# A change to a kernel

A Trainium2 kernel in Tile. Each change is traced through the code before it is run; then its result is given, and at the end why.

## The inputs

From the reference program:

~~~python
D_MODEL = 1024
BATCH = 1
SEQ = 512
DEPTH = 2
BLOCK = 128
HEAD_DIM = 64
N_HEADS_FOX = 16
N_HEADS_DIL = 16
WIDTH_FOX = N_HEADS_FOX * HEAD_DIM
WIDTH_DIL = N_HEADS_DIL * HEAD_DIM
DIL_PATTERNS = ((128, 1), (512, 4), (2048, 16))
N_HEADS_RET = 4
RET_QK_DIM = 256
RET_V_DIM = 512
RET_CHUNK = 128
ROT_BASE = 10000.0
EPS = 1e-6
NEG = -1e30
N_EVEN = (DEPTH + 1) // 2
N_ODD = DEPTH // 2
EVEN_IN = 4 * WIDTH_FOX + N_HEADS_FOX + 4 * WIDTH_DIL
EVEN_MIX = WIDTH_FOX + WIDTH_DIL
ODD_IN = 2 * N_HEADS_RET * RET_QK_DIM + 2 * N_HEADS_RET * RET_V_DIM
ODD_MIX = N_HEADS_RET * RET_V_DIM
kernel_name = "hybrid_fox_dilated_retention_trunk"
f32 = jnp.float32
_drawn_inputs = setup_inputs
def setup_inputs(seed: int = 0) -> dict:
    key = jax.random.key(seed)
    ks = jax.random.split(key, 12)
    x = jax.random.normal(ks[0], (BATCH, SEQ, D_MODEL), f32)
    even_norm = 1.0 + 0.02 * jax.random.normal(ks[1], (N_EVEN, D_MODEL), f32)
    even_w_in = jax.random.normal(ks[2], (N_EVEN, D_MODEL, EVEN_IN), f32) * D_MODEL ** -0.5
    even_b_f = jax.random.uniform(ks[3], (N_EVEN, N_HEADS_FOX), f32, 1.0, 5.0)
    even_w_out = jax.random.normal(ks[4], (N_EVEN, EVEN_MIX, D_MODEL), f32) * EVEN_MIX ** -0.5
    odd_norm = 1.0 + 0.02 * jax.random.normal(ks[5], (N_ODD, D_MODEL), f32)
    odd_w_in = jax.random.normal(ks[6], (N_ODD, D_MODEL, ODD_IN), f32) * D_MODEL ** -0.5
    odd_w_out = jax.random.normal(ks[7], (N_ODD, ODD_MIX, D_MODEL), f32) * ODD_MIX ** -0.5
    final_norm = 1.0 + 0.02 * jax.random.normal(ks[8], (D_MODEL,), f32)
    return {"x": x, "even_norm": even_norm, "even_w_in": even_w_in, "even_b_f": even_b_f,
            "even_w_out": even_w_out, "odd_norm": odd_norm, "odd_w_in": odd_w_in,
            "odd_w_out": odd_w_out, "final_norm": final_norm}
def setup_inputs(seed=0):
    import zlib
    import numpy as np
    out = dict(_drawn_inputs(seed))
    spreads = {}
    factors = {'even_norm': 6.559,
     'final_norm': 8.992,
     'odd_norm': 8.0,
     'odd_w_in': 2.768,
     'odd_w_out': 2.772}
    for name, (base, spread) in spreads.items():
        noise = np.random.default_rng([zlib.crc32(name.encode()), seed]).standard_normal(out[name].shape)
        drawn = base * np.exp(spread * noise) if base else spread * noise
        out[name] = __import__('jax').numpy.asarray(drawn.astype(out[name].dtype))
    for name, factor in factors.items():
        out[name] = (out[name] * factor).astype(out[name].dtype)
    return out
~~~

## The kernel

This version passes the check below. Lines that stand in the diff are not repeated here, as marked.

~~~python
from contextlib import ExitStack
import numpy as np
import concourse.bass as bass
from concourse import mybir
from concourse._compat import with_exitstack
F32 = mybir.dt.float32
F32R = mybir.dt.float32r
AF = mybir.ActivationFunctionType
ALU = mybir.AluOpType
PSUM = bass.MemoryType.PSUM
P = 128
S = 512
D = 1024
KT = D // P
NT = S // P
EPS = 1e-6
MASKED = 1e30
OFF = (0, 128, 384, 768)
OFFT = (0, 512, 896, 1152)
TRI = 1280
def _tables():
    p = np.arange(P)[:, None]
    g = np.arange(S)[None, :]
    ident = np.eye(P, dtype=np.float32)
    d = p - g + 384
    mult = ((d >= 0) & (d <= 128)).astype(np.int64)
    mult += (d >= 0) & (d % 4 == 0)
    mult += (d >= 0) & (d % 16 == 0)
    dil = np.where(mult > 0, -np.log(np.maximum(mult, 1).astype(np.float64)), MASKED).astype(np.float32)
    causal = np.where(np.arange(P)[None, :] <= p, 0.0, MASKED).astype(np.float32)
    half = 128
    inv = (np.float32(1.0) / (np.float32(10000.0) ** np.linspace(0.0, 1.0, half, dtype=np.float32))).astype(np.float32)
    ang = (np.arange(S, dtype=np.float32)[None, :] * inv[:, None]).astype(np.float32)
    rot = np.stack([np.cos(ang.astype(np.float64)), np.sin(ang.astype(np.float64))], axis=1).astype(np.float32)
    lg = np.log1p(-np.power(np.float32(2.0), np.float32(-5.0) - np.arange(4, dtype=np.float32))).astype(np.float32)
    rel = (g - p).astype(np.float64)
    dec = np.where(rel[:, None, :] >= 0,
                   np.exp(lg.astype(np.float64)[None, :, None] * np.maximum(rel, 0.0)[:, None, :]),
                   0.0) / 16.0
    return {"ident": ident, "dil": dil, "causal": causal, "rot": rot, "dec": dec.astype(np.float32)}
@with_exitstack
def trunk(ctx: ExitStack, tc, x, even_norm, even_w_in, even_b_f, even_w_out,
          odd_norm, odd_w_in, odd_w_out, final_norm, ident_d, dil_d, causal_d, rot_d, dec_d, out):
    nc = tc.nc
    pe, act, dve, pool = nc.tensor, nc.scalar, nc.vector, nc.gpsimd
    dma = nc.sync.dma_start
    keep = ctx.enter_context(tc.tile_pool(name="keep", bufs=1))
    wp = ctx.enter_context(tc.tile_pool(name="wp", bufs=3))
    sm = ctx.enter_context(tc.tile_pool(name="sm", bufs=4))
    pp = ctx.enter_context(tc.tile_pool(name="pp", bufs=3, space=PSUM))
    ps_s = ctx.enter_context(tc.tile_pool(name="ps_s", bufs=2, space=PSUM))
    ps_t = ctx.enter_context(tc.tile_pool(name="ps_t", bufs=2, space=PSUM))
    ps_o = ctx.enter_context(tc.tile_pool(name="ps_o", bufs=1, space=PSUM))
    def r32(ap):
        return ap.bitcast(F32)
    xres = keep.tile([P, NT, D], F32, name="xres")
    xT = keep.tile([P, 2, KT, S], F32R, name="xT")
    xsrc = x[0].rearrange("(t p) d -> p t d", p=P)
    for t in range(NT):
# ... lines 60 to 79 stand in the diff
            dve.tensor_tensor(lo, src, r32(hi), ALU.subtract)
# ... lines 81 to 87 stand in the diff
            for k in range(4):
                kt = 4 * q + k
# ... lines 90 to 148 stand in the diff
    with ExitStack() as l0:
        cst = l0.enter_context(tc.tile_pool(name="cst0", bufs=1))
        qp = l0.enter_context(tc.tile_pool(name="qp", bufs=5))
        gp = l0.enter_context(tc.tile_pool(name="gp", bufs=2))
        ap_ = l0.enter_context(tc.tile_pool(name="ap", bufs=4))
        dil = cst.tile([P, S], F32, name="dil")
        dma(out=dil, in_=dil_d)
        causal = cst.tile([P, P], F32, name="causal")
        dma(out=causal, in_=causal_d)
        bf = cst.tile([16, 1], F32, name="bf")
        dma(out=bf, in_=even_b_f.rearrange("o h -> h o"))
        c_th = cst.tile([P, NT, 16], F32, name="c_th")
# ... lines 161 to 167 stand in the diff
            l = cst.tile([P, KT, 16], F32R, name="fwl")
            split(h, l, raw)
# ... lines 170 to 176 stand in the diff
                pe.transpose(zt[:, t, :], z[:, t * P:(t + 1) * P], ident[0:16, 0:16])
            def tl(n):
                return cst.tile([P, NT * 16], F32, tag=n, name=n)
            zz = tl("f_z")
            dve.tensor_copy(zz, zt.rearrange("p t h -> p (t h)"))
            nz = tl("f_nz")
            dve.tensor_scalar(nz, zz, -1.0, None, ALU.mult)
            na = tl("f_na")
            dve.tensor_tensor(na, zz, nz, ALU.min)
            e = tl("f_e")
            act.activation(e, na, AF.Exp)
            den = tl("f_den")
            dve.tensor_scalar(den, e, 2.0, None, ALU.add)
            rec = tl("f_rec")
            dve.reciprocal(rec, den)
            s = tl("f_s")
            dve.tensor_tensor(s, e, rec, ALU.mult)
            s2 = tl("f_s2")
            dve.tensor_tensor(s2, s, s, ALU.mult)
            pol = tl("f_pol")
            dve.tensor_scalar(pol, s2, 1.0 / 21.0, None, ALU.mult)
            for n in (19, 17, 15, 13, 11, 9, 7, 5, 3):
                dve.scalar_tensor_tensor(pol, pol, 1.0 / n, s2, ALU.add, ALU.mult)
            dve.scalar_tensor_tensor(pol, pol, 1.0, s, ALU.add, ALU.mult)
            mz = tl("f_mz")
            dve.tensor_scalar(mz, zz, 0.0, None, ALU.min)
            lf = tl("f_lf")
            dve.scalar_tensor_tensor(lf, pol, -2.0, mz, ALU.mult, ALU.add)
# ... lines 205 to 213 stand in the diff
            for t in range(NT):
# ... lines 215 to 223 stand in the diff
                dma(out=r32(qb[64:128, :, :]), in_=r32(qa[64:128, :, :]))
                dma(out=r32(qb[0:64, 0, :]), in_=r32(qa[64:128, 1, :]))
# ... lines 226 to 333 stand in the diff
        ap1 = l1.enter_context(tc.tile_pool(name="ap1", bufs=2))
        rot = cst.tile([P, 2, S], F32, name="rot")
        dma(out=rot, in_=rot_d)
# ... lines 337 to 411 stand in the diff
    import numpy as _np
    import concourse.bacc as _bacc
    import concourse.tile as _tile
    from concourse import mybir as _mybir
    from concourse.bass_utils import run_bass_kernel_spmd as _run
    nc = _bacc.Bacc("TRN2", target_bir_lowering=False, num_devices=1)
    arrays, args = {}, []
    named = [(name, _np.ascontiguousarray(inputs[name])) for name in _INS] + list(_tables().items())
    for name, a in named:
        arrays[f"in_{name}_dram"] = a
        args.append(nc.dram_tensor(f"in_{name}_dram", a.shape, _mybir.dt.from_np(a.dtype), kind="ExternalInput").ap())
    for i, (shape, dtype) in enumerate(_OUTS):
        dt = _mybir.dt.from_np(_np.dtype(dtype))
        args.append(nc.dram_tensor(f"out_{i}_dram", shape, dt, kind="ExternalOutput").ap())
    with _tile.TileContext(nc) as tc:
        trunk(tc, *args)
    r = _run(nc, [arrays], core_ids=[0])
    got = tuple(r.results[0][f"out_{i}_dram"] for i in range(len(_OUTS)))
    return got[0]
~~~

## The check

Each version is built for the chip and then run in the instruction-level simulator with its race detector on. The run must end, and the outputs must be finite and agree with the reference within bounds. A version can fail by a data race, a semaphore race, a deadlock, NaN or inf, wrong values, a read of memory that it has not written, or a refusal by the build. The simulator fills memory that was never written with NaN and refuses most reads of bytes that still belong to an earlier tile. Tile gives a tile its slot at its first write; tiles of one tag take their slots in the order in which the code first writes them, while other ready work may be reordered; a deadlock over slots is found when the kernel is built. The race detector takes semaphore waits and drains, with what follows from them, as order. Queue order serves between TensorE's matmuls and transposes, except in the row-tile case below; on another engine it does not order a compute instruction's write after an earlier compute instruction's read, whatever the distance. It also counts as data races, when nothing orders them, two engines on one PSUM bank and 32-partition quadrant, reads included; two matmuls from different row tiles of one tiling mode into one bank and quadrant; and two Pool instructions in which different Q7 cores both read or both write the same 16 partitions, the cores being counted from each operand's start partition. A wait on an engine's compute instruction covers its earlier compute instructions. Most reads of SBUF or PSUM bytes last written under another tensor's name are refused, padding included.

## Change 1, to the kernel above

~~~diff
--- before.py
+++ after.py
@@ -60,20 +60,26 @@
         dma(out=xres[:, t, :], in_=xsrc[:, t, :])
     ident = keep.tile([P, P], F32, name="ident")
     dma(out=ident, in_=ident_d)
-    eps = keep.tile([P, 1], F32, name="eps")
-    pool.memset(eps, EPS)
     def norm_gain(g_row):
         g = keep.tile([P, D], F32, tag="gain", name="gain")
         dma(out=g, in_=g_row.partition_broadcast(P))
         return g
+    def rstd_of(v):
+        sd = sm.tile([P, 1], F32, tag="sd", name="sd")
+        act.activation(sd, v, AF.Sqrt)
+        r = sm.tile([P, 1], F32, tag="rs", name="rs")
+        dve.reciprocal(r, sd)
+        e = sm.tile([P, 1], F32, tag="re", name="re")
+        dve.scalar_tensor_tensor(e, r, v, r, ALU.mult, ALU.mult)
+        dve.tensor_scalar(e, e, -0.5, 1.5, ALU.mult, ALU.add)
+        dve.tensor_tensor(r, r, e, ALU.mult)
+        return r
     def rms(t, gain, dst):
         ss = sm.tile([P, 1], F32, tag="ss", name="ss")
         act.activation(dst, xres[:, t, :], AF.Square, accum_out=ss)
-        sd = sm.tile([P, 1], F32, tag="sd", name="sd")
-        act.activation(sd, ss, AF.Sqrt, bias=eps, scale=1.0 / D)
-        rs = sm.tile([P, 1], F32, tag="rs", name="rs")
-        dve.reciprocal(rs, sd)
-        dve.scalar_tensor_tensor(dst, xres[:, t, :], rs, gain, ALU.mult, ALU.mult)
+        v = sm.tile([P, 1], F32, tag="var", name="var")
+        dve.tensor_scalar(v, ss, 1.0 / D, EPS, ALU.mult, ALU.add)
+        dve.scalar_tensor_tensor(dst, xres[:, t, :], rstd_of(v), gain, ALU.mult, ALU.mult)
     def split(hi, lo, src, scale=1.0):
         act.activation(hi, src, AF.Copy, scale=scale)
         if scale == 1.0:
@@ -81,7 +87,7 @@
         else:
             dve.scalar_tensor_tensor(lo, src, scale, r32(hi), ALU.mult, ALU.subtract)
     def norm_transpose(t, gain):
-        xn = sm.tile([P, D], F32, tag="xn", name="xn", bufs=2)
+        xn = wp.tile([P, D], F32, tag="raw", name="xn")
         rms(t, gain, xn)
         for q in range(2):
             ps = ps_t.tile([P, 4, P], F32, tag="t", name="ps_xt")
@@ -90,59 +96,125 @@
                 pe.transpose(ps[:, k, :], xn[:, kt * P:(kt + 1) * P], ident)
             dst = xT[:, :, 4 * q:4 * q + 4, t * P:(t + 1) * P]
             split(dst[:, 0], dst[:, 1], ps)
-    def weights(src, deinterleave=False):
-        kt, n = src.shape[0] // P, src.shape[1]
-        raw = wp.tile([P, kt, n], F32, tag="raw", name="w_raw")
-        dma(out=raw, in_=src.rearrange("(k p) c -> p k c", p=P))
-        h = wp.tile([P, kt, n], F32R, tag="wh", name="w_h")
-        l = wp.tile([P, kt, n], F32R, tag="wl", name="w_l")
-        if deinterleave:
-            r = raw.rearrange("p k (f two) -> p k two f", two=2)
-            h4 = h.rearrange("p k (two f) -> p k two f", two=2)
-            l4 = l.rearrange("p k (two f) -> p k two f", two=2)
-            for e in range(2):
-                split(h4[:, :, e], l4[:, :, e], r[:, :, e])
-        else:
-            split(h, l, raw)
-        return h, l
+    plan, loaded, ready = [], [], []
+    def load_next():
+        if plan:
+            src, de = plan.pop(0)
+            raw = wp.tile([P, src.shape[0] // P, src.shape[1]], F32, tag="raw", name="w_raw")
+            dma(out=raw, in_=src.rearrange("(k p) c -> p k c", p=P))
+            loaded.append((raw, de))
+    def split_next():
+        if loaded:
+            raw, de = loaded.pop(0)
+            shape = list(raw.shape)
+            h = wp.tile(shape, F32R, tag="wh", name="w_h", bufs=4)
+            l = wp.tile(shape, F32R, tag="wl", name="w_l", bufs=4)
+            if de:
+                r = raw.rearrange("p k (f two) -> p k two f", two=2)
+                h4 = h.rearrange("p k (two f) -> p k two f", two=2)
+                l4 = l.rearrange("p k (two f) -> p k two f", two=2)
+                for e in range(2):
+                    split(h4[:, :, e], l4[:, :, e], r[:, :, e])
+            else:
+                split(h, l, raw)
+            ready.append((h, l))
+        load_next()
+    def weights():
+        split_next()
+        return ready.pop(0)
+    MM = 0.216
     def three(ps, ah, al, bh, bl, first, last):
         pe.matmul(ps, lhsT=ah, rhs=bh, start=first, stop=False)
         pe.matmul(ps, lhsT=ah, rhs=bl, start=False, stop=False)
         pe.matmul(ps, lhsT=al, rhs=bh, start=False, stop=last)
-    def proj_features(w, c0, deinterleave=False):
-        ps = [pp.tile([P, S], F32, tag="p", name=f"pf{b}") for b in range(2)]
-        for kc in range(2):
-            h, l = weights(w[kc * 512:(kc + 1) * 512, c0:c0 + 256], deinterleave)
-            for b in range(2):
-                for k in range(4):
-                    kt = kc * 4 + k
-                    cs = slice(b * P, (b + 1) * P)
-                    three(ps[b], h[:, k, cs], l[:, k, cs], xT[:, 0, kt, :], xT[:, 1, kt, :],
-                          kt == 0, kt == KT - 1)
-        return ps
-    def proj_tokens(w, c0):
-        ps = [pp.tile([P, 2, 256], F32, tag="p", name=f"pt{b}") for b in range(2)]
-        for kc in range(2):
-            h, l = weights(w[kc * 512:(kc + 1) * 512, c0:c0 + 256])
-            for t in range(NT):
-                for k in range(4):
-                    kt = kc * 4 + k
-                    ts_ = slice(t * P, (t + 1) * P)
-                    three(ps[t // 2][:, t % 2, :], xT[:, 0, kt, ts_], xT[:, 1, kt, ts_], h[:, k, :], l[:, k, :],
-                          kt == 0 and t % 2 == 0, kt == KT - 1 and t % 2 == 1)
-        return ps
-    def out_proj(yh, yl, w, r0, nk):
-        for cq in range(2):
-            ws = [weights(w[r0 + 256 * i:r0 + 256 * (i + 1), cq * 512:(cq + 1) * 512]) for i in range(nk // 2)]
-            for t in range(NT):
-                ps = pp.tile([P, 512], F32, tag="p", name="po")
-                for k in range(nk):
-                    h, l = ws[k // 2]
-                    ts_ = slice(t * P, (t + 1) * P)
-                    three(ps, yh[:, k, ts_], yl[:, k, ts_], h[:, k % 2, :], l[:, k % 2, :], k == 0, k == nk - 1)
-                xr = xres[:, t, cq * 512:(cq + 1) * 512]
-                dve.tensor_tensor(xr, ps, xr, ALU.add)
-    win = even_w_in[0]
+    def proj_features(w, c0, done, deinterleave=False):
+        chunks = [(w[kc * 512:(kc + 1) * 512, c0:c0 + 256], deinterleave) for kc in range(2)]
+        def work():
+            ps = [pp.tile([P, S], F32, tag="p", name=f"pf{b}") for b in range(2)]
+            for kc in range(2):
+                h, l = weights()
+                for b in range(2):
+                    for k in range(4):
+                        kt = kc * 4 + k
+                        cs = slice(b * P, (b + 1) * P)
+                        three(ps[b], h[:, k, cs], l[:, k, cs], xT[:, 0, kt, :], xT[:, 1, kt, :],
+                              kt == 0, kt == KT - 1)
+                        if kt == KT - 1:
+                            done(b, ps[b])
+                        yield 3 * MM
+        return chunks, work(), 48 * MM
+    def proj_tokens(w, c0, done):
+        chunks = [(w[kc * 512:(kc + 1) * 512, c0:c0 + 256], False) for kc in range(2)]
+        def work():
+            ps = [pp.tile([P, 2, 256], F32, tag="p", name=f"pt{b}") for b in range(2)]
+            for kc in range(2):
+                h, l = weights()
+                for t in range(NT):
+                    for k in range(4):
+                        kt = kc * 4 + k
+                        ts_ = slice(t * P, (t + 1) * P)
+                        three(ps[t // 2][:, t % 2, :], xT[:, 0, kt, ts_], xT[:, 1, kt, ts_], h[:, k, :], l[:, k, :],
+                              kt == 0 and t % 2 == 0, kt == KT - 1 and t % 2 == 1)
+                        if kt == KT - 1 and t % 2 == 1:
+                            done(t // 2, ps[t // 2])
+                        yield 1.5 * MM
+        return chunks, work(), 48 * MM
+    def out_proj(y, w, r0, nk, by_tile=None):
+        nc_ = nk // 2
+        chunks = [(w[r0 + 256 * i:r0 + 256 * (i + 1), cq * 512:(cq + 1) * 512], False)
+                  for cq in range(2) for i in range(nc_)]
+        def one(t, cq, ws):
+            yh, yl = y()
+            ps = pp.tile([P, 512], F32, tag="p", name="po")
+            for k in range(nk):
+                h, l = ws[k // 2]
+                ts_ = slice(t * P, (t + 1) * P)
+                three(ps, yh[:, k, ts_], yl[:, k, ts_], h[:, k % 2, :], l[:, k % 2, :], k == 0, k == nk - 1)
+                if k == nk - 1:
+                    xr = xres[:, t, cq * 512:(cq + 1) * 512]
+                    dve.tensor_tensor(xr, ps, xr, ALU.add)
+                yield 3 * MM
+        def work():
+            if by_tile is None:
+                for cq in range(2):
+                    ws = [weights() for _ in range(nc_)]
+                    for t in range(NT):
+                        yield from one(t, cq, ws)
+            else:
+                ws = [[weights() for _ in range(nc_)] for cq in range(2)]
+                for t in range(NT):
+                    for cq in range(2):
+                        yield from one(t, cq, ws[cq])
+                    by_tile(t)
+        return chunks, work(), 24 * nk * MM
+    def interleave(steps, fillers):
+        total = sum(f[2] for f in fillers)
+        spent, n = 0.0, len(steps)
+        flow = (c for f in fillers for c in f[1])
+        for i, step in enumerate(steps):
+            step()
+            while spent < total * (i + 1) / n - 0.3:
+                c = next(flow, None)
+                if c is None:
+                    break
+                spent += c
+        for _ in flow:
+            pass
+    win, win1 = even_w_in[0], odd_w_in[0]
+    late, R = {}, []
+    for hd in range(4):
+        r = dict(hd=hd)
+        qk = [proj_features(win1, c0 + 256 * hd, lambda b, ps, r=r, n=n: late["rotate"](r, n)(b, ps), True)
+              for n, c0 in (("k", 1024), ("q", 0))]
+        v, g = ([proj_tokens(win1, c0 + 512 * hd + 256 * c, lambda b, ps, r=r, n=n, c=c: late[n](r, c)(b, ps))
+                 for c in range(2)] for n, c0 in (("v", 2048), ("g", 4096)))
+        r["proj"] = v + g + qk if hd == 0 else qk + g + v
+        r["out"] = out_proj(lambda r=r: r["y"], odd_w_out[0], 512 * hd, 4,
+                            by_tile=(lambda t: late["final"](t)) if hd == 3 else None)
+        R.append(r)
+    fillers1 = R[0]["proj"] + [f for n in range(4) for f in (([R[n - 1]["out"]] if n else [])
+                                                             + (R[n + 1]["proj"] if n < 3 else []))] + [R[3]["out"]]
+    plan1 = [c for f in fillers1 for c in f[0]]
     gain0 = norm_gain(even_norm[0])
     for t in range(NT):
         norm_transpose(t, gain0)
@@ -161,7 +233,7 @@
         c_dram = l0.enter_context(tc.tile_pool(name="cdram", bufs=1, space=bass.MemoryType.DRAM)).tile(
             [16, S], F32, name="c_dram")
         def forget_gates():
-            c_hs = ap_.tile([16, S], F32, tag="bias", name="c_hs", bufs=1)
+            c_hs = ap_.tile([16, S], F32, tag="bias", name="c_hs", bufs=3)
             raw = cst.tile([P, KT, 16], F32, name="fw")
             dma(out=raw, in_=win[:, 4096:4112].rearrange("(k p) c -> p k c", p=P))
             h = cst.tile([P, KT, 16], F32R, name="fwh")
@@ -170,7 +242,7 @@
             pf = pp.tile([P, S], F32, tag="p", name="pfa")
             for kt in range(KT):
                 three(pf[0:16, :], h[:, kt, :], l[:, kt, :], xT[:, 0, kt, :], xT[:, 1, kt, :], kt == 0, kt == KT - 1)
-            z = ap_.tile([16, S], F32, tag="y", name="fz", bufs=1)
+            z = ap_.tile([16, S], F32, tag="cs", name="fz", bufs=2)
             act.activation(z, pf[0:16, :], AF.Identity, bias=bf, scale=1.0)
             zt = ps_t.tile([P, NT, 16], F32, tag="t", name="ps_zt")
             for t in range(NT):
@@ -205,9 +277,9 @@
             lt = ps_t.tile([16, S], F32, tag="t", name="ps_lt")
             for t in range(NT):
                 pe.transpose(lt[:, t * P:(t + 1) * P], lf[:, t * 16:(t + 1) * 16], ident)
-            lfs = ap_.tile([16, S], F32, tag="tmp", name="lfs", bufs=1)
+            lfs = ap_.tile([16, S], F32, tag="bias", name="lfs", bufs=3)
             dve.tensor_copy(lfs, lt)
-            zero = ap_.tile([16, S], F32, tag="cs", name="zero16", bufs=1)
+            zero = ap_.tile([16, S], F32, tag="cs", name="zero16", bufs=2)
             pool.memset(zero, 0.0)
             dve.tensor_tensor_scan(c_hs, lfs, zero, 0.0, ALU.add, ALU.add)
             ct = ps_t.tile([P, NT, 16], F32, tag="t", name="ps_ct")
@@ -215,9 +287,19 @@
                 pe.transpose(ct[:, t, :], c_hs[:, t * P:(t + 1) * P], ident[0:16, 0:16])
             dve.tensor_scalar(c_th, ct, -1.0, None, ALU.mult)
             dma(out=c_dram, in_=c_hs)
-        def qk_heads(ps, is_q):
-            res = []
-            if is_q:
+        def evac_k(store):
+            def done(b, ps):
+                ka = qp.tile([P, S], F32R, tag="k", name="ka", bufs=6)
+                kb = qp.tile([P, S], F32R, tag="k", name="kb", bufs=6)
+                kl = qp.tile([P, S], F32R, tag="kl", name="kl", bufs=1)
+                split(ka, kl, ps)
+                dma(out=r32(kb[64:128, :]), in_=r32(kl[64:128, :]))
+                dma(out=r32(kb[0:64, :]), in_=r32(ka[64:128, :]))
+                dma(out=r32(ka[64:128, :]), in_=r32(kl[0:64, :]))
+                store.extend([ka, kb])
+            return done
+        def evac_q(store):
+            def done(b, ps):
                 qa = qp.tile([P, 2, S], F32R, tag="q", name="qa")
                 qb = qp.tile([P, 2, S], F32R, tag="q", name="qb")
                 split(qa[:, 0, :], qa[:, 1, :], ps, scale=-0.125)
@@ -226,108 +308,157 @@
                 dma(out=r32(qb[0:64, 1, :]), in_=r32(qa[64:128, 0, :]))
                 dma(out=r32(qa[64:128, 0, :]), in_=r32(qa[0:64, 1, :]))
                 dma(out=r32(qa[64:128, 1, :]), in_=r32(qa[0:64, 0, :]))
-                return qa, qb
-            ka = qp.tile([P, S], F32R, tag="k", name="ka")
-            kb = qp.tile([P, S], F32R, tag="k", name="kb")
-            kl = qp.tile([P, S], F32R, tag="kl", name="kl", bufs=1)
-            split(ka, kl, ps)
-            dma(out=r32(kb[64:128, :]), in_=r32(ka[64:128, :]))
-            dma(out=r32(kb[0:64, :]), in_=r32(kl[64:128, :]))
-            dma(out=r32(ka[64:128, :]), in_=r32(kl[0:64, :]))
-            return ka, kb
-        def group_proj(base):
-            g = {}
-            v = gp.tile([P, NT, 4, P], F32R, tag="v", name="v")
-            for b, ps in enumerate(proj_tokens(win, base["v"])):
+                store.extend([qa, qb])
+            return done
+        def evac_v(store):
+            def done(b, ps):
+                if b == 0:
+                    store.append(gp.tile([P, NT, 4, P], F32R, tag="v", name="v"))
                 src = ps.rearrange("p t (h d) -> p t h d", d=64)
-                vv = v[:, 2 * b:2 * b + 2]
-                for hd in range(4):
-                    hi = slice(0, 64) if hd % 2 == 0 else slice(64, 128)
-                    lo = slice(64, 128) if hd % 2 == 0 else slice(0, 64)
-                    split(vv[:, :, hd, hi], vv[:, :, hd, lo], src[:, :, hd, :])
-            g["v"] = v
-            g["k"] = [t for ps in proj_features(win, base["k"]) for t in qk_heads(ps, False)]
-            g["q"] = [t for ps in proj_features(win, base["q"]) for t in qk_heads(ps, True)]
-            gate = gp.tile([P, 2, S], F32, tag="gate", name="gate")
-            for b, ps in enumerate(proj_features(win, base["g"])):
-                dve.tensor_copy(gate[:, b, :], ps)
-            act.activation(gate, gate, AF.Silu)
-            g["g"] = gate
-            return g
-        def head_attention(q, k, v, hd, bias):
-            st = sm.tile([P, 3, NT], F32, tag="st", name="st")
-            pr = []
-            for i in range(NT):
+                vv = store[0][:, 2 * b:2 * b + 2]
+                split(vv[:, :, 0::2, 0:64], vv[:, :, 0::2, 64:128], src[:, :, 0::2, :])
+                split(vv[:, :, 1::2, 64:128], vv[:, :, 1::2, 0:64], src[:, :, 1::2, :])
+            return done
+        def evac_gate(store):
+            def done(b, ps):
+                if b == 0:
+                    store.append(gp.tile([P, 2, S], F32, tag="gate", name="gate"))
+                dve.tensor_copy(store[0][:, b, :], ps)
+                if b == 1:
+                    act.activation(store[0], store[0], AF.Silu)
+            return done
+        def softmax_block(hs, i):
+            n = P * (i + 1)
+            q, k = hs["q"], hs["k"]
+            ps = ps_s.tile([P, S], F32, tag="s", name="ps_s")
+            qs = slice(i * P, (i + 1) * P)
+            pe.matmul(ps[:, 0:n], lhsT=q[:, 0, qs], rhs=k[:, 0:n], start=True, stop=False)
+            pe.matmul(ps[:, 0:n], lhsT=q[:, 1, qs], rhs=k[:, 0:n], start=False, stop=True)
+            st = sm.tile([P, 3], F32, tag="st", name="st", bufs=8)
+            pi = ap_.tile([P, n], F32, tag=f"p{i}", name="pi", bufs=2)
+            dve.tensor_tensor_reduce(pi[:, 0:n], ps[:, 0:n], hs["bias"](i), 1.0, 3e38, ALU.add, ALU.min,
+                                     st[:, 0:1])
+            act.activation(pi[:, 0:n], pi[:, 0:n], AF.Exp, bias=st[:, 0:1], scale=-1.0, accum_out=st[:, 1:2])
+            dve.reciprocal(st[:, 2:3], st[:, 1:2])
+            pool.tensor_scalar(pi[:, 0:n], pi[:, 0:n], st[:, 2:3], 1.0, ALU.mult, ALU.mult)
+            hs["p"][i] = pi
+        def transpose_block(hs, j):
+            n = S - P * j
+            pt = ps_t.tile([P, S], F32, tag="t", name="ps_pt")
+            for i in range(j, NT):
+                pe.transpose(pt[:, (i - j) * P:(i - j + 1) * P], hs["p"][i][:, j * P:(j + 1) * P], ident)
+            th = ap_.tile([P, S], F32R, tag="pth", name="pth", bufs=3)
+            tl = ap_.tile([P, S], F32R, tag="ptl", name="ptl", bufs=3)
+            split(th[:, 0:n], tl[:, 0:n], pt[:, 0:n])
+            hs["pt"][j] = th, tl
+        def pv_block(hs, j):
+            n = S - P * j
+            if j == 0:
+                hs["o"] = ps_o.tile([P, S], F32, tag="o", name="ps_o")
+            po, v = hs["o"], hs["v"][:, j, hs["hd"], :]
+            th, tl = hs["pt"][j]
+            pe.matmul(po[:, j * P:S], lhsT=v, rhs=th[:, 0:n], start=(j == 0), stop=False)
+            pe.matmul(po[:, j * P:S], lhsT=v, rhs=tl[:, 0:n], start=False, stop=(j == NT - 1))
+        def finish_head(hs):
+            g, (pair, e), po = hs["g"], divmod(hs["hd"], 2), hs["o"]
+            if e == 0:
+                g["y"] = ap_.tile([P, S], F32, tag="y", name="y", bufs=1)
+                g["tmp"] = ap_.tile([P, S], F32, tag="tmp", name="tmp", bufs=1)
+                if pair == 0:
+                    g["yh"] = gp.tile([P, 2, S], F32R, tag="yh", name="yh")
+                    g["yl"] = gp.tile([P, 2, S], F32R, tag="yl", name="yl")
+            y, tmp = g["y"], g["tmp"]
+            stay, move = (slice(0, 64), slice(64, 128)) if e == 0 else (slice(64, 128), slice(0, 64))
+            act.activation(tmp[stay, :], po[move, :], AF.Copy)
+            dve.tensor_tensor(y[stay, :], po[stay, :], tmp[stay, :], ALU.add)
+            if e == 1:
+                pool.tensor_tensor(y, y, g["gate"][0][:, pair, :], ALU.mult)
+                split(g["yh"][:, pair, :], g["yl"][:, pair, :], y)
+        def fox_bias(head):
+            made = {}
+            def make(i):
+                if "cs" not in made:
+                    made["cs"] = ap_.tile([P, S], F32, tag="cs", name="cs", bufs=2)
+                    dma(out=made["cs"], in_=c_dram[head, :].partition_broadcast(P))
                 n = P * (i + 1)
-                ps = ps_s.tile([P, S], F32, tag="s", name="ps_s")
-                qs = slice(i * P, (i + 1) * P)
-                pe.matmul(ps[:, 0:n], lhsT=q[:, 0, qs], rhs=k[:, 0:n], start=True, stop=False)
-                pe.matmul(ps[:, 0:n], lhsT=q[:, 1, qs], rhs=k[:, 0:n], start=False, stop=True)
-                pi = ap_.tile([P, S], F32, tag="p", name="pi")
-                dve.tensor_tensor_reduce(pi[:, 0:n], ps[:, 0:n], bias(i), 1.0, 3e38, ALU.add, ALU.min,
-                                         st[:, 0, i:i + 1])
-                act.activation(pi[:, 0:n], pi[:, 0:n], AF.Exp, bias=st[:, 0, i:i + 1], scale=-1.0,
-                               accum_out=st[:, 1, i:i + 1])
-                dve.reciprocal(st[:, 2, i:i + 1], st[:, 1, i:i + 1])
-                pool.tensor_scalar(pi[:, 0:n], pi[:, 0:n], st[:, 2, i:i + 1], 1.0, ALU.mult, ALU.mult)
-                pr.append(pi)
-            po = ps_o.tile([P, S], F32, tag="o", name="ps_o")
-            for j in range(NT):
-                n = S - P * j
-                pt = ps_t.tile([P, S], F32, tag="t", name="ps_pt")
-                for i in range(j, NT):
-                    pe.transpose(pt[:, (i - j) * P:(i - j + 1) * P], pr[i][:, j * P:(j + 1) * P], ident)
-                th = ap_.tile([P, S], F32R, tag="pth", name="pth", bufs=3)
-                tl = ap_.tile([P, S], F32R, tag="ptl", name="ptl", bufs=3)
-                split(th[:, 0:n], tl[:, 0:n], pt[:, 0:n])
-                pe.matmul(po[:, j * P:S], lhsT=v[:, j, hd, :], rhs=th[:, 0:n], start=(j == 0), stop=False)
-                pe.matmul(po[:, j * P:S], lhsT=v[:, j, hd, :], rhs=tl[:, 0:n], start=False, stop=(j == NT - 1))
-            return po
-        def group_attention(g, bias_of):
-            yh = gp.tile([P, 2, S], F32R, tag="yh", name="yh")
-            yl = gp.tile([P, 2, S], F32R, tag="yl", name="yl")
-            for pair in range(2):
-                y = ap_.tile([P, S], F32, tag="y", name="y", bufs=1)
-                tmp = ap_.tile([P, S], F32, tag="tmp", name="tmp", bufs=1)
-                for e in range(2):
-                    hd = 2 * pair + e
-                    po = head_attention(g["q"][hd], g["k"][hd], g["v"], hd, bias_of(hd))
-                    keep_, move = (slice(0, 64), slice(64, 128)) if e == 0 else (slice(64, 128), slice(0, 64))
-                    act.activation(tmp[keep_, :], po[move, :], AF.Copy)
-                    dve.tensor_tensor(y[keep_, :], po[keep_, :], tmp[keep_, :], ALU.add)
-                pool.tensor_tensor(y, y, g["g"][:, pair, :], ALU.mult)
-                split(yh[:, pair, :], yl[:, pair, :], y)
-            return yh, yl
-        def fox_bias(head):
-            cs = ap_.tile([P, S], F32, tag="cs", name="cs", bufs=1)
-            dma(out=cs, in_=c_dram[head, :].partition_broadcast(P))
-            bias = ap_.tile([P, TRI], F32, tag="bias", name="bias", bufs=1)
-            for i in range(NT):
-                n = P * (i + 1)
-                ct = c_th[:, i, head:head + 1]
-                row = bias[:, OFF[i]:OFF[i] + n]
-                pool.tensor_scalar(row, cs[:, 0:n], 1.0, ct, ALU.mult, ALU.add)
+                row = ap_.tile([P, S], F32, tag="bias", name="bias", bufs=3)
+                pool.tensor_scalar(row[:, 0:n], made["cs"][:, 0:n], 1.0, c_th[:, i, head:head + 1],
+                                   ALU.mult, ALU.add)
                 pool.tensor_tensor(row[:, n - P:n], row[:, n - P:n], causal, ALU.add)
-            return lambda i: bias[:, OFF[i]:OFF[i] + P * (i + 1)]
+                made[i] = row[:, 0:n]
+            return make, made.__getitem__
         def dil_bias(head):
-            return lambda i: dil[:, 384 - P * i:S]
-        groups = []
-        for j in range(4):
-            groups.append((dict(q=4112 + 256 * j, k=5136 + 256 * j, v=6160 + 256 * j, g=7184 + 256 * j),
-                           dil_bias, 0, 1024 + 256 * j))
-        for j in range(4):
-            groups.append((dict(q=256 * j, k=1024 + 256 * j, v=2048 + 256 * j, g=3072 + 256 * j),
-                           fox_bias, 4 * j, 256 * j))
-        for n, (base, bias, h0, r0) in enumerate(groups):
-            if n == 3:
-                forget_gates()
-            g = group_proj(base)
-            yh, yl = group_attention(g, lambda hd: bias(h0 + hd))
-            out_proj(yh, yl, even_w_out[0], r0, 2)
-    win1 = odd_w_in[0]
-    gain1 = norm_gain(odd_norm[0])
-    for t in range(NT):
-        norm_transpose(t, gain1)
+            return (lambda i: None), (lambda i: dil[:, 384 - P * i:S])
+        G = []
+        for base, bias, h0, r0 in (
+                [((4112 + 256 * j, 5136 + 256 * j, 6160 + 256 * j, 7184 + 256 * j), dil_bias, 0, 1024 + 256 * j)
+                 for j in range(4)] +
+                [((256 * j, 1024 + 256 * j, 2048 + 256 * j, 3072 + 256 * j), fox_bias, 4 * j, 256 * j)
+                 for j in range(4)]):
+            g = dict(q=[], k=[], v=[], gate=[], r0=r0, heads=[])
+            cq, ck, cv, cg = base
+            g["proj"] = [proj_tokens(win, cv, evac_v(g["v"])), proj_features(win, cg, evac_gate(g["gate"])),
+                         proj_features(win, ck, evac_k(g["k"])), proj_features(win, cq, evac_q(g["q"]))]
+            g["out"] = out_proj(lambda g=g: (g["yh"], g["yl"]), even_w_out[0], r0, 2)
+            for hd in range(4):
+                make, get = bias(h0 + hd)
+                g["heads"].append(dict(g=g, hd=hd, make=make, bias=get, p={}, pt={}))
+            G.append(g)
+        heads = [h for g in G for h in g["heads"]]
+        def gates():
+            forget_gates()
+            yield 6.0
+        def last_tile(t):
+            if t == 0:
+                late["gain1"] = norm_gain(odd_norm[0])
+            norm_transpose(t, late["gain1"])
+        G[7]["out"] = out_proj(lambda: (G[7]["yh"], G[7]["yl"]), even_w_out[0], G[7]["r0"], 2, by_tile=last_tile)
+        order = []
+        for n in range(8):
+            f = []
+            if n == 2:
+                f.append(([], gates(), 6.0))
+            nxt = G[n + 1]["proj"] if n < 7 else []
+            f += nxt[:1]
+            if n:
+                f.append(G[n - 1]["out"])
+            f += nxt[1:]
+            order.append(f)
+        for f in G[0]["proj"] + [f for fs in order for f in fs] + [G[7]["out"]]:
+            plan.extend(f[0])
+        plan.extend(plan1)
+        def step(hn, k):
+            def go():
+                ahead = 4 * hn + k + 2
+                if ahead < 4 * len(heads) and hn < len(heads):
+                    heads[ahead // 4]["make"](3 - ahead % 4)
+                if hn < len(heads):
+                    hs = heads[hn]
+                    hs["q"], hs["k"] = hs["g"]["q"][hs["hd"]], hs["g"]["k"][hs["hd"]]
+                    hs["v"] = hs["g"]["v"][0]
+                    softmax_block(hs, 3 - k)
+                if 0 <= hn - 1 < len(heads):
+                    transpose_block(heads[hn - 1], k)
+                if k == 0:
+                    if 0 <= hn - 2:
+                        pv_block(heads[hn - 2], 3)
+                        finish_head(heads[hn - 2])
+                elif 0 <= hn - 1 < len(heads):
+                    pv_block(heads[hn - 1], k - 1)
+            return go
+        load_next()
+        load_next()
+        split_next()
+        for f in G[0]["proj"]:
+            for _ in f[1]:
+                pass
+        for n in range(8):
+            steps = [step(hn, k) for hn in range(4 * n, 4 * n + 4) for k in range(4)]
+            if n == 7:
+                steps += [step(32, k) for k in range(4)] + [step(33, 0)]
+            interleave(steps, order[n])
+        for _ in G[7]["out"][1]:
+            pass
     with ExitStack() as l1:
         cst = l1.enter_context(tc.tile_pool(name="cst1", bufs=1))
         hp = l1.enter_context(tc.tile_pool(name="hp", bufs=1))
@@ -337,75 +468,101 @@
         cos, sin = rot[:, 0, :], rot[:, 1, :]
         dec = cst.tile([P, 4, S], F32, name="dec")
         dma(out=dec, in_=dec_d)
-        def rotated(c0, tag):
-            x1, x2 = proj_features(win1, c0, deinterleave=True)
-            hi = hp.tile([P, 2, S], F32R, tag=tag + "h", name=tag + "h", bufs=1)
-            lo = hp.tile([P, 2, S], F32R, tag=tag + "l", name=tag + "l", bufs=1)
-            t = [ap1.tile([P, S], F32, tag=f"rt{i}", name=f"rt{i}", bufs=1) for i in range(4)]
-            dve.tensor_tensor(t[0], x1, cos, ALU.mult)
-            dve.tensor_tensor(t[2], x1, sin, ALU.mult)
-            dve.tensor_tensor(t[1], x2, sin, ALU.mult)
-            dve.tensor_tensor(t[3], x2, cos, ALU.mult)
-            pool.tensor_tensor(t[0], t[0], t[1], ALU.subtract)
-            pool.tensor_tensor(t[2], t[2], t[3], ALU.add)
-            split(hi[:, 0, :], lo[:, 0, :], t[0])
-            split(hi[:, 1, :], lo[:, 1, :], t[2])
-            return hi, lo
-        for hd in range(4):
-            vh = hp.tile([P, NT, S], F32R, tag="vh", name="vh")
-            vl = hp.tile([P, NT, S], F32R, tag="vl", name="vl")
-            for c in range(2):
+        def rotate_done(r, which):
+            def done(b, ps):
+                if b == 0:
+                    r["t"] = [ap1.tile([P, S], F32, tag=f"rt{i}", name=f"rt{i}", bufs=1) for i in range(4)]
+                    dve.tensor_tensor(r["t"][0], ps, cos, ALU.mult)
+                    dve.tensor_tensor(r["t"][2], ps, sin, ALU.mult)
+                    return
+                t = r["t"]
+                hi = hp.tile([P, 2, S], F32R, tag=which + "h", name=which + "h")
+                lo = hp.tile([P, 2, S], F32R, tag=which + "l", name=which + "l")
+                dve.tensor_tensor(t[1], ps, sin, ALU.mult)
+                dve.tensor_tensor(t[3], ps, cos, ALU.mult)
+                pool.tensor_tensor(t[0], t[0], t[1], ALU.subtract)
+                pool.tensor_tensor(t[2], t[2], t[3], ALU.add)
+                split(hi[:, 0, :], lo[:, 0, :], t[0])
+                split(hi[:, 1, :], lo[:, 1, :], t[2])
+                r[which] = hi, lo
+            return done
+        def v_done(r, c):
+            def done(b, ps):
+                if b == 0 and c == 0:
+                    r["v"] = (hp.tile([P, NT, S], F32R, tag="vh", name="vh"),
+                              hp.tile([P, NT, S], F32R, tag="vl", name="vl"))
                 cs = slice(256 * c, 256 * (c + 1))
-                for b, ps in enumerate(proj_tokens(win1, 2048 + 512 * hd + 256 * c)):
-                    split(vh[:, 2 * b:2 * b + 2, cs], vl[:, 2 * b:2 * b + 2, cs], ps)
-            gate = hp.tile([P, NT, S], F32, tag="gate1", name="gate1", bufs=2)
-            for c in range(2):
+                split(r["v"][0][:, 2 * b:2 * b + 2, cs], r["v"][1][:, 2 * b:2 * b + 2, cs], ps)
+            return done
+        def g_done(r, c):
+            def done(b, ps):
+                if b == 0 and c == 0:
+                    r["g"] = hp.tile([P, NT, S], F32, tag="gate1", name="gate1", bufs=2)
                 cs = slice(256 * c, 256 * (c + 1))
-                for b, ps in enumerate(proj_tokens(win1, 4096 + 512 * hd + 256 * c)):
-                    dve.tensor_copy(gate[:, 2 * b:2 * b + 2, cs], ps)
-            act.activation(gate, gate, AF.Silu)
-            kh, kl = rotated(1024 + 256 * hd, "k")
-            qh, ql = rotated(256 * hd, "q")
-            ah = hp.tile([P, TRI], F32R, tag="ah", name="ah")
-            al = hp.tile([P, TRI], F32R, tag="al", name="al")
-            for j in range(NT):
-                n = S - P * j
-                ps = ps_s.tile([P, S], F32, tag="s", name="ps_a")
-                for e in range(2):
-                    three(ps[:, 0:n], kh[:, e, j * P:(j + 1) * P], kl[:, e, j * P:(j + 1) * P],
-                          qh[:, e, j * P:S], ql[:, e, j * P:S], e == 0, e == 1)
-                a = ap1.tile([P, S], F32, tag="a", name="a")
-                dve.tensor_tensor(a[:, 0:n], ps[:, 0:n], dec[:, hd, 0:n], ALU.mult)
-                split(ah[:, OFFT[j]:OFFT[j] + n], al[:, OFFT[j]:OFFT[j] + n], a[:, 0:n])
-            yh = hp.tile([P, 4, S], F32R, tag="y1h", name="y1h")
-            yl = hp.tile([P, 4, S], F32R, tag="y1l", name="y1l")
-            for i in range(NT):
-                po = ps_o.tile([P, S], F32, tag="o", name="ps_r")
-                for j in range(i + 1):
-                    c = OFFT[j] + (i - j) * P
-                    three(po, ah[:, c:c + P], al[:, c:c + P], vh[:, j, :], vl[:, j, :], j == 0, j == i)
-                stt = sm.tile([P, 6], F32, tag="bn", name="bn")
-                dve.bn_stats(stt, po)
-                mv = sm.tile([P, 2], F32, tag="mv", name="mv")
-                dve.bn_aggr(mv, stt)
-                sd = sm.tile([P, 1], F32, tag="sd", name="sd1")
-                act.activation(sd, mv[:, 1:2], AF.Sqrt, bias=eps, scale=1.0)
-                rs = sm.tile([P, 1], F32, tag="rs", name="rs1")
-                dve.reciprocal(rs, sd)
-                yn = ap1.tile([P, S], F32, tag="yn", name="yn")
-                dve.tensor_scalar(yn, po, mv[:, 0:1], rs, ALU.subtract, ALU.mult)
-                pool.tensor_tensor(yn, yn, gate[:, i, :], ALU.mult)
-                pt = ps_t.tile([P, 4, P], F32, tag="t", name="ps_yt")
-                for k in range(4):
-                    pe.transpose(pt[:, k, :], yn[:, k * P:(k + 1) * P], ident)
-                split(yh[:, :, i * P:(i + 1) * P], yl[:, :, i * P:(i + 1) * P], pt)
-            out_proj(yh, yl, odd_w_out[0], 512 * hd, 4)
-    gainf = norm_gain(final_norm)
-    dst = out[0].rearrange("(t p) d -> p t d", p=P)
-    for t in range(NT):
-        o = sm.tile([P, D], F32, tag="xn", name="o", bufs=2)
-        rms(t, gainf, o)
-        dma(out=dst[:, t, :], in_=o)
+                dve.tensor_copy(r["g"][:, 2 * b:2 * b + 2, cs], ps)
+                if b == 1 and c == 1:
+                    act.activation(r["g"], r["g"], AF.Silu)
+            return done
+        def scores(r, j):
+            n = S - P * j
+            (kh, kl), (qh, ql) = r["k"], r["q"]
+            if j == 0:
+                r["a"] = (hp.tile([P, TRI], F32R, tag="ah", name="ah"), hp.tile([P, TRI], F32R, tag="al", name="al"))
+            ps = ps_s.tile([P, S], F32, tag="s", name="ps_a")
+            for e in range(2):
+                three(ps[:, 0:n], kh[:, e, j * P:(j + 1) * P], kl[:, e, j * P:(j + 1) * P],
+                      qh[:, e, j * P:S], ql[:, e, j * P:S], e == 0, e == 1)
+            a = ap1.tile([P, S], F32, tag="a", name="a")
+            dve.tensor_tensor(a[:, 0:n], ps[:, 0:n], dec[:, r["hd"], 0:n], ALU.mult)
+            split(r["a"][0][:, OFFT[j]:OFFT[j] + n], r["a"][1][:, OFFT[j]:OFFT[j] + n], a[:, 0:n])
+        def retain(r, i):
+            (ah, al), (vh, vl) = r["a"], r["v"]
+            po = ps_o.tile([P, S], F32, tag="o", name="ps_r")
+            for j in range(i + 1):
+                c = OFFT[j] + (i - j) * P
+                three(po, ah[:, c:c + P], al[:, c:c + P], vh[:, j, :], vl[:, j, :], j == 0, j == i)
+            stt = sm.tile([P, 6], F32, tag="bn", name="bn")
+            dve.bn_stats(stt, po)
+            mv = sm.tile([P, 2], F32, tag="mv", name="mv")
+            dve.bn_aggr(mv, stt)
+            v = sm.tile([P, 1], F32, tag="var", name="var1")
+            dve.tensor_scalar(v, mv[:, 1:2], EPS, None, ALU.add)
+            yn = ap1.tile([P, S], F32, tag="yn", name="yn")
+            dve.tensor_scalar(yn, po, mv[:, 0:1], rstd_of(v), ALU.subtract, ALU.mult)
+            pool.tensor_tensor(yn, yn, r["g"][:, i, :], ALU.mult)
+            r["yn", i] = yn
+        def y_block(r, i):
+            if i == 0:
+                r["y"] = (hp.tile([P, 4, S], F32R, tag="y1h", name="y1h"), hp.tile([P, 4, S], F32R, tag="y1l", name="y1l"))
+            pt = ps_t.tile([P, 4, P], F32, tag="t", name="ps_yt")
+            for k in range(4):
+                pe.transpose(pt[:, k, :], r["yn", i][:, k * P:(k + 1) * P], ident)
+            split(r["y"][0][:, :, i * P:(i + 1) * P], r["y"][1][:, :, i * P:(i + 1) * P], pt)
+        def steps_of(r):
+            f = [(scores, 0), (scores, 1), (retain, 0), (scores, 2), (retain, 1), (y_block, 0), (scores, 3),
+                 (retain, 2), (y_block, 1), (retain, 3), (y_block, 2), (y_block, 3)]
+            return [lambda fn=fn, i=i: fn(r, i) for fn, i in f]
+        late.update(rotate=rotate_done, v=v_done, g=g_done)
+        for f in R[0]["proj"]:
+            for _ in f[1]:
+                pass
+        for n in range(4):
+            fill = []
+            if n:
+                fill.append(R[n - 1]["out"])
+            if n < 3:
+                fill += R[n + 1]["proj"]
+            interleave(steps_of(R[n]), fill)
+        dst = out[0].rearrange("(t p) d -> p t d", p=P)
+        def final(t):
+            if t == 0:
+                late["gain"] = norm_gain(final_norm)
+            o = wp.tile([P, D], F32, tag="raw", name="o")
+            rms(t, late["gain"], o)
+            dma(out=dst[:, t, :], in_=o)
+        late["final"] = final
+        for _ in R[3]["out"][1]:
+            pass
 _INS = ['x', 'even_norm', 'even_w_in', 'even_b_f', 'even_w_out', 'odd_norm', 'odd_w_in', 'odd_w_out', 'final_norm']
 _OUTS = [((1, 512, 1024), 'float32')]
 def kernel(**inputs):
~~~

### Trace

1. The diff, hunk by hunk.
 - `eps` goes. `rstd_of` takes over tags "sd" and "rs" and adds "re", and `rms` uses "var". `xn` moves from "sm" to wp tag "raw".
 - `weights` becomes `plan`/`loaded`/`ready`; "wh" and "wl" take `bufs=4`, where the pool had 3.
 - The projections and `out_proj` become generators, and `interleave` spreads them among attention steps.
 - `forget_gates` moves tiles among the tags: "bias" bufs 3, "cs" bufs 2.
 - `evac_k` swaps its DMA sources, "k" gets 6 slots, and `evac_v` splits strided head pairs.
 - Probabilities get tags "p0" to "p3" with 2 slots each. Bias becomes `[P, S]` rows. Attention is pipelined across heads.
 - Layer 1 gets the same treatment, and the final tiles use "raw".

2. Is `rstd_of` right? `e = r*v*r`, then `1.5 - 0.5*e`, then `r*e`: one Newton step for v to the power -1/2. Each operand is `[P,1]` in SBUF and written first. `v` holds `ss/D + EPS`, as the old bias and scale gave. This is sound.

3. Does the swap in `evac_k` break scores? For the second head, `kb` is now [hi; lo]. `qb[:,0]` is [lo; hi] and `qb[:,1]` is [hi; lo]. The first matmul gives lo·hi + hi·lo and the second hi·hi + lo·lo. The same four products are summed, so the values hold.

4. `evac_v`: `vv[:, :, 0::2, 0:64]` is two tokens by heads 0 and 2 by 64, matching `src[:, :, 0::2, :]`. Odd heads put hi in 64:128, as before. Every column of `v` is written.

5. SBUF space: the old total is near the limit, so it is added in bytes per partition. The Trainium skill's SBUF page gives 224 KiB active and about 208 KiB usable after the DMA scratch: 212992 B.
 - keep: xres 16384, xT 32768, ident 512, gain 4096: 53760.
 - wp, before: 3 tags × 3 × 4096 = 36864.
 - sm, before: xn 8192 and under 1 KiB of small tiles.
 - cst0, from the visible names: dil 2048, causal 512, c_th 256, the three gate-weight tiles 1536, eleven `f_` tiles 2816, bf small: about 7200.
 - qp, before: q 5×4096, k 5×2048, kl 2048: 32768.
 - gp: v 2×8192, gate, yh and yl 2×4096 each: 40960.
 - ap, before: p 8192, pth 6144, ptl 6144, y, tmp and cs 2048 each, bias 5120: 31744.
 The old sum is about 212400, just under 212992, which agrees with a version that builds.

6. The same sum after the change.
 - keep: 53760.
 - wp: raw 3×4096, wh 4×4096, wl 4×4096: 45056.
 - sm: xn is gone; under about 1.5 KiB remains.
 - cst0: about 7200.
 - qp: q 20480, k 6×2048 = 12288, kl 2048: 34816.
 - gp: 40960.
 - ap: p0 to p3 are 2×(512+1024+1536+2048) = 10240, pth 6144, ptl 6144, y 2048, tmp 2048, cs 2×2048, bias 3×2048: 36864.
 Without sm the total is 53760 + 45056 + 7200 + 34816 + 40960 + 36864 = 218656. This is over 212992 by more than 5.5 KiB. The growth is wp +8192, qp +2048, ap +5120, less 8192 for xn. All these pools are open together inside `l0`; `l1` opens only after it closes.

7. Does anything hand space back? Slots of one tag share only `bufs` places, and each size above is that tag's maximum. The removed `eps` is one small tile. The "raw" tag already had 4096 B slots, so `xn` adds none. No line brings the sum under the limit.

8. Next, the interleaving. Is `yh` complete when `out_proj` reads it? For n=1 the fillers are v, out of group 0, gate, k, q, each 48×0.216 = 10.368, total 51.84 over 16 steps. Head 3's `finish_head` runs at `hn=5, k=0`, which is i=4. After i=3 the target is 12.96 - 0.3 = 12.66. The v filler ends at 10.368, so out starts: k=0 brings 11.016, and k=1 brings 11.664.

9. That k=1 step traces `yh[:, 1, ts_]` and `yl[:, 1, ts_]` at i=3. Pair 1 is written only by `split(g["yh"][:, pair, :], ...)` at e=1 of head 3, at i=4. Pair 0 has been written, so the tile has its slot, but pair 1 of group 0 holds no data of its own. The read comes before the write in code order, so no dependence delays it. n=7 does likewise: its only filler is out of group 6, the k=1 step is traced at i=1 (0.648 < 0.687), and head 27 finishes at i=4. This is a second fault, met in the run.

10. Other slot orders, briefly. Rows of "bias" live at steps s, s+1 and s+2, three slots, and `make` runs two steps ahead. "pth" has at most two live. "o" is finished at k=0 and rewritten at k=1. For "k", group n+1's third tile is written near i=12, after head 0's scores. No cycle shows.

11. PSUM: pp 3, ps_s 2, ps_t 2 and ps_o 1 make 8 banks, unchanged.

12. Weighing: two faults stand. The layer 0 pools need at least 218656 B per partition against about 212992, which stops the build whatever the schedule. If the space were larger than stated, the early read of pair 1 of `yh` in `out_proj` would fail the run as an unwritten read. The build comes first, so the forecast is a refusal for lack of SBUF space.

Verdict before the run: the build refuses it (chance of passing: 4 in 100).

### Result

The version was refused by the build.

~~~text
ValueError: Not enough space for pool "ap" with 36 kb per partition, max_allocated=0 in MemoryType.SB. There was 29.1875 kb per partition left
  Pool allocated at kernel.py:225
  line 584, in kernel: trunk(tc, *args)
~~~

## Trying a fix

Step 6 found the shortage: pool "ap" needs its 36864 B, the message's 36 kb, and 29.1875 kb remain, so 6.8125 kb must go. "yh" and "yl" in `gp` hold two 4096 B slots each, and one each frees 8 kb. Step 9's early read goes with it, by delaying the fillers.

~~~diff
--- before.py
+++ after.py
@@ -366,6 +366,6 @@
                 g["tmp"] = ap_.tile([P, S], F32, tag="tmp", name="tmp", bufs=1)
                 if pair == 0:
-                    g["yh"] = gp.tile([P, 2, S], F32R, tag="yh", name="yh")
-                    g["yl"] = gp.tile([P, 2, S], F32R, tag="yl", name="yl")
+                    g["yh"] = gp.tile([P, 2, S], F32R, tag="yh", name="yh", bufs=1)
+                    g["yl"] = gp.tile([P, 2, S], F32R, tag="yl", name="yl", bufs=1)
             y, tmp = g["y"], g["tmp"]
             stay, move = (slice(0, 64), slice(64, 128)) if e == 0 else (slice(64, 128), slice(0, 64))
@@ -414,7 +414,13 @@
             norm_transpose(t, late["gain1"])
         G[7]["out"] = out_proj(lambda: (G[7]["yh"], G[7]["yl"]), even_w_out[0], G[7]["r0"], 2, by_tile=last_tile)
+        def pause(cost):
+            def idle():
+                yield cost
+            return [], idle(), cost
         order = []
         for n in range(8):
             f = []
+            if n:
+                f.append(pause(8.0))
             if n == 2:
                 f.append(([], gates(), 6.0))
@@ -424,4 +430,6 @@
                 f.append(G[n - 1]["out"])
             f += nxt[1:]
+            if n == 7:
+                f.append(pause(16.0))
             order.append(f)
         for f in G[0]["proj"] + [f for fs in order for f in fs] + [G[7]["out"]]:
~~~

Pool "ap" then has 37.1875 kb for 36 kb. `out_proj` starts at i=4 or later, after `finish_head`. It is fully traced by i=8, or by i=11 for n=7, before the single "yh" and "yl" slots are rewritten at i=12. Layer 1 adds up to roughly 204800 B and fits. What remains is slot waits in layer 1, where "kh" and "y1h" are rewritten before the earlier tile's last reads in code order, and faults that the build refusal hid. Chance of passing: 72 in 100.

The patched version passed the check.

The pass confirms that the pools now fit and that the delayed fillers run clean in the simulator; the patched version was not run on a chip. For the check, the patch cures both faults. It gives up the second slots of "yh" and "yl" and holds `out_proj` and the next projections back by `pause`. No hunk was tested alone, so the need for `pause(16.0)` is not proven. The feared slot waits in layer 1 did not stop the build.

## Why change 1 failed

The build's rule decides: a pool must fit in what the open pools leave per partition. Before, three slots each for "wh" and "wl" kept the sum just under the limit.

The second rule is that a dependence follows code order, so a read traced before its write waits for nothing. Before, `group_attention` returned finished `yh` and `yl` before `out_proj` was called.

On a chip. The build refuses this version, so no program exists and nothing reaches a chip.

The trace in hindsight. The forecast of a refusal for SBUF space was right, and steps 5 to 7 decided it. The excess of 5664 B before sm agrees with the message once the small tiles are added. The second fault, in steps 8 and 9, recounts from the code, but no run showed it: the build stopped the failing version first, and the patched version moves `out_proj` behind `finish_head`. The pass fits that account and does not prove it.

To carry over. When a change raises `bufs`, adds tags or enlarges tiles in a kernel whose SBUF is nearly full, add up in bytes every pool open at once, and set what moved tiles return against what the extra slots take.
